# A change to a kernel

A Trainium2 kernel in Tile. Each change is traced through the code before it is run; then its result is given, and at the end why.

## The inputs

From the reference program:

~~~python
D_MODEL = 1024
BATCH = 1
SEQ = 256
DEPTH = 2
GRID_W = 64
CTX_LEN = 256
N_MIXERS = 3
N_LAYERS_A = (DEPTH + 2) // N_MIXERS
N_LAYERS_B = (DEPTH + 1) // N_MIXERS
N_LAYERS_C = DEPTH // N_MIXERS
N_MOD = 6
HEAD_DIM = 64
N_HEADS = D_MODEL // (2 * HEAD_DIM)
V_HEAD_DIM = 2 * HEAD_DIM
Q_BLOCK = 128
ROPE_THETA = 10000.0
D_FF = 4 * D_MODEL
HYENA_EMB_DIM = 33
HYENA_FILTER_ORDER = 64
HYENA_SHORT_WIDTH = 3
HYENA_DECAY_TARGET = 1e-2
HYENA_FAST_DECAY_PCT = 0.3
HYENA_SLOW_DECAY_PCT = 1.5
CONV_WIDTH = 31
NORM_EPS = 1e-6
LN_EPS = 1e-5
DEPTH_2 = 1
MIX = D_MODEL // 2
GM_CHUNK = 128
GM_GROUPS = 4
GM_GW = MIX // GM_GROUPS
CONV_WIDTH_2 = 4
LRU_BLOCKS = 8
LRU_BW = MIX // LRU_BLOCKS
LRU_C = 8.0
N_HEADS_2 = 8
HEAD_DIM_2 = MIX // N_HEADS_2
N_KV = 2
HPG = N_HEADS_2 // N_KV
CMP_LEN = 32
CMP_STRIDE = 16
SLC_LEN = 64
SLC_TOPN = 8
WIN = 512
NSA_Q = N_HEADS_2 * HEAD_DIM_2
NSA_KV = N_KV * HEAD_DIM_2
POOL_WINDOWS = (2, 4, 8, 16)
POOL_GROUPS = len(POOL_WINDOWS)
EPS = 1e-6
def setup_inputs(seed=0):
    out = dict(first_inputs(seed))
    for name, value in second_inputs(seed + 1).items():
        if name != "x":
            out[name + "_2"] = value
    return out
def setup_inputs(seed=0):
    import zlib
    import numpy as np
    out = dict(_drawn_inputs(seed))
    spreads = {}
    factors = {'hy_b_short': 2.827,
     'hy_b_out': 29.431,
     'gm_norm_g_2': 32.541,
     'gm_b_2': 27.744,
     'lru_ba_2': 64.0,
     'lru_bx_2': 51.35,
     'cmp_pe_2': 59.614,
     'pool_scale_2': 22.033,
     'router_b_group_2': 56.104,
     'router_b_expert_2': 42.949,
     'final_norm_g_2': 8.366,
     'attn_subln': 3.244,
     'hy_b_in': 4.776,
     'conv_b_2': 6.045,
     'lru_wa_2': 3.603,
     'norm2_g_2': 8.0}
    for name, (base, spread) in spreads.items():
        noise = np.random.default_rng([zlib.crc32(name.encode()), seed]).standard_normal(out[name].shape)
        drawn = base * np.exp(spread * noise) if base else spread * noise
        out[name] = jnp.asarray(drawn.astype(out[name].dtype))
    for name, factor in factors.items():
        out[name] = (out[name] * factor).astype(out[name].dtype)
    return out
~~~

## The kernel

This version passes the check below. Parts that the changes do not touch are left out, as marked.

~~~python
import math
from contextlib import ExitStack, nullcontext
from functools import partial
from itertools import chain, cycle
import numpy as np
import concourse.bass as bass
import concourse.tile as tile
from concourse import mybir
from concourse._compat import with_exitstack
F32 = mybir.dt.float32
F32R = mybir.dt.float32r
BF16 = mybir.dt.bfloat16
# ... lines 13 to 15 left out
AX = mybir.AxisListType
PSUM = bass.MemoryType.PSUM
D = 1024
# ... lines 19 to 21 left out
NPRE = 7
# ... lines 23 to 37 left out
    th = 2 * np.pi / 512 * (k + 0.5)
# ... lines 39 to 71 left out
    ww = (np.float32(2.0 * math.pi) * t.astype(np.float32) / np.float32(256)).astype(np.float32)
# ... lines 73 to 82 left out
    cols, at = [], {}
# ... lines 84 to 86 left out
        at[name] = (o, v.shape[1])
# ... lines 88 to 93 left out
        self.t, self.at = t, {n: [2 * i, 2 * i + 1] for i, n in enumerate(names)}
    def tile(self, shape, dtype, name):
        i = self.at[name].pop(0)
        self.at[name].append(i)
        return self.t[:, i * 512:i * 512 + 512]
class Kernel:
# ... lines 100 to 102 left out
        P = lambda name, bufs, **kw: ctx.enter_context(tc.tile_pool(name=name, bufs=bufs, **kw))
        self.cp = P("cp", 1)
        self.sp = P("sp", 4)
        self.raw_st = ExitStack()
        self.rawp = self.raw_st.enter_context(self.pool("rawp", 3, side="right"))
        self.half_st = ExitStack()
        self.hip = self.half_st.enter_context(self.pool("hip", 5))
        self.lop = self.half_st.enter_context(self.pool("lop", 5))
        self.acc = P("acc", 4, space=PSUM)
        self.psp = P("psp", 4, space=PSUM)
# ... lines 113 to 117 left out
    def pool(self, name, bufs=1, side=None):
        return self.tc.tile_pool(name=name, bufs=bufs, reuse_waits="tile", side=side)
    def ps(self):
        return self.psp.tile([128, 512], F32, name="ps")
# ... lines 122 to 134 left out
        return self.rawp.tile([128, 2048], F32, name="raw")
    def raw(self, src, pool=None):
        t = (pool or self.rawp).tile([128, 2048], F32, name="raw")
        n = src.shape[1] * (src.shape[2] if len(src.shape) == 3 else 1)
        v = t[:, 0:n]
        if len(src.shape) == 3:
            v = v.rearrange("p (a b) -> p a b", a=src.shape[1])
        self.nc.sync.dma_start(v, src)
        return t
    def split(self, hi, lo, src, scale=None, pin=lambda ins: ins):
        nc = self.nc
        if scale is None:
            pin(nc.scalar.activation(hi, src, AF.Copy))
            pin(nc.vector.tensor_sub(lo, src, hi.bitcast(F32)))
        else:
            nc.scalar.activation(hi, src, AF.Copy, scale=scale)
            nc.vector.scalar_tensor_tensor(lo, src, scale, hi.bitcast(F32), op0=ALU.mult, op1=ALU.subtract)
    def weight_parts(self, src, by, raw=None):
        raw = self.raw(src) if raw is None else raw
        a, b = src.shape[1], src.shape[2]
        rv = raw.rearrange("p (a b) -> p a b", a=a)
        def half(h, pin=lambda ins: ins):
            hi = self.hip.tile([128, 1024], F32R, name="whi")
            lo = self.lop.tile([128, 1024], F32R, name="wlo")
# ... lines 159 to 168 left out
    def weight(self, src, by, raw=None):
# ... lines 170 to 175 left out
    def small(self, n, name, p=128):
        return self.sp.tile([128, n], F32, name=name)
    def rstd(self, ss, n, name, scale=1.0 / D, eps=1e-6):
        r = self.small(n, name + "_r")
        self.nc.gpsimd.tensor_scalar(r, ss, scale, eps, op0=ALU.mult, op1=ALU.add)
# ... lines 181 to 196 left out
        ident = cp.tile([128, 128], F32, name="ident")
        nc.gpsimd.memset(ident, 1.0)
        nc.gpsimd.affine_select(ident, ident, pattern=[[1, 128]], base=0, channel_multiplier=-1,
                                compare_op=ALU.is_equal, fill=0.0)
# ... lines 201 to 213 left out
        self.ident = ident
        self.ones = cp.tile([128, 128], F32, name="ones")
        nc.vector.memset(self.ones, 1.0)
        self.mhalf = cp.tile([128, 16], F32, name="mhalf")
        nc.vector.memset(self.mhalf, -0.5)
        self.r0, self.r1, self.r2 = r0, r1, r2
        th = cp.tile([16, 128], F32, name="cth")
        nc.scalar.activation(th, rc, AF.Tanh, scale=0.5)
        nc.vector.scalar_tensor_tensor(th, th, 1.0, rc, op0=ALU.add, op1=ALU.mult)
        nc.vector.tensor_scalar(th, th, 0.5, None, op0=ALU.mult)
# ... lines 224 to 226 left out
        pt = self.ps()
# ... lines 228 to 255 left out
        ps = [self.ps() for _ in range(3)]
# ... lines 257 to 270 left out
        pt = self.ps()
# ... lines 272 to 279 left out
        pt = self.ps()
# ... lines 281 to 303 left out
            g = self.gp.tile([128, D], F32, name="gate")
# ... lines 305 to 351 left out
        for _ in range(n):
# ... lines 353 to 356 left out
        for _ in gen:
# ... lines 358 to 368 left out
    def norm_u(self, src, t, G, sh, hi, lo, col=0):
# ... lines 370 to 372 left out
    def norm_steps(self, src, t, G, sh, hi, lo, bank, pin, col=0):
        nc, tr = self.nc, self.tr
        cs = slice(col + t * 128, col + t * 128 + 128)
# ... lines 376 to 419 left out
        acc, gate = carry
        halves = [x for s in srcs for x in self.weight_parts(s, "k")]
        ww = [x() for x in halves[:early]]
        pin = self.tc.keep_in_program_order
        ps, yg, r = {}, {}, {}
# ... lines 425 to 429 left out
            junk = tr.tile([128, D], BF16, name="junk", bufs=2)
# ... lines 431 to 440 left out
        def cols(t, i):
            ts = slice(t * 128, t * 128 + 128)
            if i == 0:
                ps[t] = self.ps2()
            for kc in range(8):
                wh, wl = ww[2 * i + kc // 4]
                self.mm3(ps[t][:, i * 256:i * 256 + 256], hi[:, kc, ts], lo[:, kc, ts], wh[:, kc % 4, :], wl[:, kc % 4, :],
                         start=(i == 0 and kc == 0), stop=(kc == 7), skip_group_check=True)
# ... lines 449 to 457 left out
    def units(self, acc, us, first=False, last=False, tmajor=False, ts=(0, 1), hs=(0, 1)):
# ... lines 459 to 469 left out
    def proj_t(self, ps, w, hi, lo, cols=slice(0, 256)):
# ... lines 471 to 511 left out
        nc.vector.tensor_reduce(ls, lp, axis=AX.X, op=ALU.add)
# ... lines 513 to 664 left out
        gate = self.bg_until(0, 2)
# ... lines 666 to 743 left out
    def filters(self, pool, kf):
# ... lines 745 to 751 left out
        wo = self.rawp.tile([128, 2048], F32, name="raw")
# ... lines 753 to 756 left out
        for i in range(3):
# ... lines 758 to 766 left out
            mid = float(np.float32(np.floor((2 * math.pi - hi_) * 2 ** 21) / 2 ** 21))
# ... lines 768 to 779 left out
        draw = self.rawp.tile([128, 2048], F32, name="raw")
# ... lines 781 to 783 left out
        for half in range(2):
            hf = pool.tile([128, 2, 512], F32, name="hf")
# ... lines 786 to 817 left out
    def hyena(self, carry, kf):
# ... lines 819 to 822 left out
        with ExitStack() as st:
# ... lines 824 to 830 left out
            cols = self.passage(carry, self.bg_until(1, 1), self.mod[1, 0], uhi, ulo,
# ... lines 832 to 835 left out
            def table(name):
                thi = dp.tile([128, 2, 2, 256], F32R, name=name + "hi")
                tlo = dp.tile([128, 2, 2, 256], F32R, name=name + "lo")
# ... lines 839 to 860 left out
            def vx(half):
                for c2 in range(2):
# ... lines 863 to 870 left out
                    def turn(zs=zs, cs=slice(c2 * 256, c2 * 256 + 256)):
# ... lines 872 to 878 left out
                    if cc == 0:
# ... lines 880 to 884 left out
                        def first(sb=sb, conv=conv, turn=turn):
# ... lines 886 to 896 left out
                    for part in (1, 2):
                        ww = self.weight(srcs[part - 1], "c")
# ... lines 899 to 905 left out
            def x0s(c2):
                ww = self.weight(w[:, :, c2 * 256:c2 * 256 + 256], "c")
# ... lines 908 to 913 left out
            def dft(half, m, y=None):
                thi, tlo = tabs["dft"]
                cs = slice(half * 512, half * 512 + 512)
                if y is None:
                    y = [[dp.tile([128, 2, 512], F32R, name=f"y{n}{i}") for i in range(2)] for n in "hl"]
                yh, yl = y
# ... lines 920 to 934 left out
            def idft(half, y):
                thi, tlo = tabs["idft"]
                yh, yl = y
                res = []
                for c2 in range(2):
                    ps = self.ps()
                    for j in range(2):
                        cs = slice((c2 * 2 + j) * 128, (c2 * 2 + j) * 128 + 128)
# ... lines 943 to 981 left out
            gate = self.bg_until(1, 2)
        self.open_tr()
        return acc, gate
    def hybrid(self, carry):
# ... lines 986 to 990 left out
        with ExitStack() as st:
            pool = st.enter_context(self.pool("hb"))
            uhi, ulo = [self.up.tile([128, 8, 256], F32R, name="raw", bufs=2) for _ in range(2)]
# ... lines 994 to 996 left out
            self.gw = wp = Scratch(self.hby.tile([128, 2048], F32, name="raw"), ("g0", "g1"))
            ys = {b: self.hby.tile([128, 2, 4, 256], F32R, name="raw") for b in (0, 1)}
# ... lines 999 to 1027 left out
            for n, b in enumerate((3, 0, 1, 2)):
# ... lines 1029 to 1034 left out
                for dp in range(4):
                    ps = self.hproj(3864 + b * D + dp * 256)
                    th = mp.tile([128, 512], F32, name="mgth", bufs=2)
# ... lines 1038 to 1043 left out
                    yh, yl = ys[b]
                    wh, wl = wbr[dp % 2]
                    for i in range(2):
                        for k in range(4):
                            cs = slice(i * 128, i * 128 + 128)
# ... lines 1049 to 1069 left out
            hT = mg.rearrange("p a (b c) -> p (a b) c", b=2)
            todo = []
            for t, h in ((0, 0), (0, 1), (1, 0), (1, 1)):
                junk = mp.tile([128, 512], F32, name="mgth", bufs=2)
# ... lines 1074 to 1081 left out
    def hproj(self, col):
        w, uhi, ulo = self.hb
        ww = self.weight(w[:, :, col:col + 256], "c")
        ps = self.ps()
# ... lines 1086 to 1095 left out
        nc.scalar.activation(s, s, AF.Tanh, scale=GELU_C)
        nc.vector.scalar_tensor_tensor(out, s, 1.0, ps, op0=ALU.add, op1=ALU.mult)
    def flat_split(self, y, sl, src, scale=None):
        hi, lo = (t[:, sl, :].rearrange("p a b -> p (a b)") for t in y)
        self.split(hi, lo, src, scale)
    def nsa_in(self, pool):
# ... lines 1102 to 1104 left out
        ps = [self.ps() for _ in range(2)]
        for k4 in range(2):
            raw = self.raw(w[:, 4 * k4:4 * k4 + 4, 2048:2560])
            for h in range(2):
                whi = self.hip.tile([128, 1024], F32R, name="whi")
                wlo = self.lop.tile([128, 1024], F32R, name="wlo")
# ... lines 1111 to 1132 left out
    def nsa(self, pool, wp, y, qT, kv):
        nc, a = self.nc, self.a
        w, uhi, ulo = self.hb
        ident = self.ident
# ... lines 1137 to 1139 left out
        src = a["cmp_pe_2"][0].rearrange("c l d -> (c l) d")
# ... lines 1141 to 1151 left out
        pt = self.ps()
# ... lines 1153 to 1157 left out
        for c in range(2):
            w1 = self.rawp.tile([128, 2048], F32, name="raw")
# ... lines 1160 to 1163 left out
            kk = []
# ... lines 1165 to 1179 left out
        hid = pool.tile([32, 128], F32, name="hid")
        hv = hps[0:32, 0:128]
        nc.scalar.activation(hid, hv, AF.Square)
        nc.vector.tensor_scalar(hid, hid, 0.044715, 1.0, op0=ALU.mult, op1=ALU.add)
        nc.vector.tensor_mul(hid, hid, hv)
        nc.scalar.activation(hid, hid, AF.Tanh, scale=GELU_C)
        nc.vector.scalar_tensor_tensor(hid, hid, 1.0, hv, op0=ALU.add, op1=ALU.mult)
# ... lines 1187 to 1195 left out
        pt = self.ps()
# ... lines 1197 to 1213 left out
        pt = self.ps()
# ... lines 1215 to 1235 left out
        nc.vector.tensor_reduce(mx, ecf, axis=AX.X, op=ALU.max)
# ... lines 1237 to 1239 left out
        nc.vector.tensor_reduce(sm, ecf, axis=AX.X, op=ALU.add)
# ... lines 1241 to 1290 left out
        def turn(es):
# ... lines 1292 to 1321 left out
        for i in range(len(us) + 2):
# ... lines 1323 to 1330 left out
            if 0 <= i - 1 < len(us):
                eT[i - 1] = turn(es.pop(i - 1))
# ... lines 1333 to 1336 left out
    def lru(self, pool, wp, y):
# ... lines 1338 to 1359 left out
        for nm in ("lru_wa_2", "lru_wx_2"):
# ... lines 1361 to 1365 left out
            bd.append(t)
        f = lambda t: t.rearrange("p a b -> p (a b)")
        gs = {}
        def rest():
            for c2 in range(2):
# ... lines 1371 to 1384 left out
                for i in range(2):
# ... lines 1386 to 1391 left out
                    nc.scalar.activation(tr, pg[:, 0:256], AF.Tanh, scale=0.5, bias=hb[:, c:c + 1])
                    nc.scalar.activation(ti, pg[:, 256:512], AF.Tanh, scale=0.5, bias=hb[:, 4 + c:5 + c])
                    nc.scalar.activation(wt[:, i, :], tr, AF.Tanh, scale=sp2[:, c:c + 1], bias=sp2[:, c:c + 1])
# ... lines 1395 to 1410 left out
                self.flat_split(y, slice(2 * c2, 2 * c2 + 2), g, 0.5)
                yield
        xps = []
        for c2 in range(2):
# ... lines 1415 to 1417 left out
            nc.scalar.activation(xp[:, :, 3:259], ps.rearrange("p (a b) -> p a b", a=2), AF.Copy)
            xps.append(xp)
# ... lines 1420 to 1425 left out
    def gmlp(self, pool, wp, y, vps):
# ... lines 1427 to 1430 left out
        gb = pool.tile([128, 4, 128], F32, name="gb")
        nc.scalar.dma_start(gb.rearrange("p a b -> p (a b)"), self.bcast(0, a["gm_b_2"], 512))
# ... lines 1433 to 1438 left out
        def rest():
            ss = self.small(2, "vss")
            for t in range(2):
                self.gelu2(vg[:, t, :], vps[t], wp)
                sq = wp.tile([128, 512], F32, name="g0")
                nc.scalar.activation(sq, vg[:, t, :], AF.Square, accum_out=ss[:, t:t + 1])
            pt = self.psp.tile([128, 4, 128], F32, name="ps")
            for g in range(4):
                nc.tensor.transpose(pt[:, g, :], ws[:, g, :], self.ident)
            nc.vector.tensor_mul(wT, pt, tri[:, None, :].to_broadcast([128, 4, 128]))
            r = self.rstd(ss, 2, "vr", scale=0.25 / 512)
# ... lines 1450 to 1454 left out
            for c2 in range(2):
# ... lines 1456 to 1464 left out
                nc.vector.tensor_add(mx.rearrange("p (g t s) -> p g t s", g=2, t=2), pt.rearrange("p (g t s) -> p g t s", g=2, t=2),
                                     gb[:, 2 * c2:2 * c2 + 2, None, :].to_broadcast([128, 2, 2, 128]))
                nc.vector.tensor_mul(ug[c2], ug[c2], mx)
                self.flat_split(y, slice(2 * c2, 2 * c2 + 2), ug[c2], 0.5)
# ... lines 1469 to 1471 left out
        for c2 in range(2):
# ... lines 1473 to 1475 left out
            ug.append(g)
        yield gen
    def pool_mixer(self, pool, wp, y):
# ... lines 1479 to 1483 left out
        Z = 16
        xs = []
        def rest():
            for g in range(4):
                x = xs[g]
                cur = x
                for k in range(g + 1):
                    d = 1 << k
                    nxt = wp.tile([128, Z + 256], F32, name="pls", bufs=3)
                    nc.vector.tensor_add(nxt[:, d:], cur[:, d:], cur[:, 0:Z + 256 - d])
                    if k < g:
                        nc.vector.memset(nxt[:, 0:d], 0.0)
                    cur = nxt
# ... lines 1497 to 1502 left out
                self.split(y[0][:, g, :], y[1][:, g, :], pt[:, 0:256], scale=k2[:, 40 + g:41 + g])
                yield
        for c2 in range(2):
            ps = self.hproj(3352 + c2 * 256)
            for i in range(2):
                x = pool.tile([128, Z + 256], F32, name=f"plx{2 * c2 + i}")
                nc.gpsimd.memset(x[:, 0:Z], 0.0)
                nc.scalar.activation(x[:, Z:], ps[:, i * 256:i * 256 + 256], AF.Copy)
                xs.append(x)
        return self.side(rest())
    def moe_prefetch(self, n):
        w = self.moe_weights(0)
        srcs = [w[i][:, :, 1024 * j:1024 * j + 1024] for i in range(2) for j in range(4)]
        w = self.moe_weights(2)
        srcs += [w[i][:, :, 1024 * j:1024 * j + 1024] for i in range(2) for j in range(4)]
        for _ in range(n):
            if len(self.fetched) < NPRE + 3:
                t = (self.pre if len(self.fetched) < NPRE else self.hby).tile([128, 2048], F32, name="raw")
                self.fetched.append(self.raw2(srcs[len(self.fetched)], t))
    def raw2(self, src, t=None):
# ... lines 1523 to 1529 stand in the diff
            if src is not None:
                for i in range(2):
                    self.nc.sync.dma_start(t[i], src[:, i])
            return t
        if src is not None:
            self.nc.sync.dma_start(t.rearrange("p (e n) -> p e n", e=2), src)
        return [t[:, 0:1024], t[:, 1024:2048]]
    def fetch(self, src):
        return self.fetched.pop(0) if self.fetched else self.raw2(src)
    def router_load(self):
        nc, a = self.nc, self.a
        self.wr = wr = self.up.tile([128, 8, 20], F32, name="wr")
        nc.scalar.dma_start(wr[:, :, 0:4], a["router_w_group_2"][0].rearrange("(k p) n -> p k n", p=128))
        nc.scalar.dma_start(wr[:, :, 4:20], a["router_w_expert_2"][0].rearrange("(k p) n -> p k n", p=128))
        self.br = br = self.up.tile([128, 20], F32, name="br")
        nc.scalar.dma_start(br[:, 0:4], self.bcast(0, a["router_b_group_2"], 4))
        nc.scalar.dma_start(br[:, 4:20], self.bcast(0, a["router_b_expert_2"], 16))
        nc.vector.tensor_mul(wr, wr, self.k2[:, 48:56, None].to_broadcast([128, 8, 20]))
# ... lines 1548 to 1551 left out
        at = {"tri_lt": self.r1, "iota": self.r2[:, 0:64], "rank": self.r0[:, 0:36]}
        for n, dst in at.items():
            nc.scalar.dma_start(dst, self.c_dram(n))
        self.tri, self.iota, self.rank = at.values()
        self.rms = []
    def router_in(self, y, t, half, hT, junk):
        nc = self.nc
        h = self.h[:, t, half * 512:half * 512 + 512]
        if half == 0:
            self.ss = self.small(2, "ss")
            if t == 0:
                self.pr = self.ps()
        ss = self.ss
        nc.vector.tensor_add(h, y, h)
        nc.vector.tensor_tensor_reduce(junk, h, h, 1.0, 0.0, ALU.mult, ALU.add, accum_out=ss[:, half:half + 1])
        pt = self.ps()
        for i in range(4):
            nc.tensor.transpose(pt[:, i * 128:i * 128 + 128], h[:, i * 128:i * 128 + 128], self.ident)
        hv = hT[:, 4 * half:4 * half + 4, t * 128:t * 128 + 128]
# ... lines 1571 to 1574 left out
        if half:
            m = self.small(1, "sm")
            nc.gpsimd.tensor_tensor(m, ss[:, 0:1], ss[:, 1:2], op=ALU.add)
            self.rms.append(self.rstd(m, 1, "rs"))
# ... lines 1579 to 1584 left out
        def norm():
            nc.vector.scalar_tensor_tensor(self.lg[:, t], pr, self.rms[t], self.br, op0=ALU.mult, op1=ALU.add)
# ... lines 1587 to 1589 left out
        return [a["moe_w_gate_2"][0, e:e + 2].rearrange("e (p k) n -> p e (k n)", p=128),
                a["moe_w_up_2"][0, e:e + 2].rearrange("e (p k) n -> p e (k n)", p=128),
                a["moe_w_down_2"][0, e:e + 2].rearrange("e (k p) n -> p e k n", p=128)]
    def moe(self, yacc):
        nc, a, tc = self.nc, self.a, self.tc
        st = ExitStack()
        post = st.enter_context(self.pool("post"))
# ... lines 1597 to 1642 stand in the diff
        V.tensor_reduce(m, X, axis=AX.X, op=ALU.max)
        V.tensor_sub(ex, X, m[:, :, None].to_broadcast([128, 10, 4]))
        nc.scalar.activation(ex, ex, AF.Exp)
        V.tensor_mul(ex, ex, top)
        V.tensor_reduce(sm, ex, axis=AX.X, op=ALU.add)
        V.reciprocal(sm, sm)
        s5 = sm.rearrange("p (t s) -> p t s", t=2)
        V.tensor_mul(go, go, s5[:, :, 1:5])
        V.tensor_mul(go, go, s5[:, :, 0:1].to_broadcast([128, 2, 4]))
        V.tensor_mul(comb.rearrange("p t (g e) -> p t g e", g=4),
                     ex.rearrange("p (t s) e -> p t s e", t=2)[:, :, 1:5, :], gb)
        pn = self.ps()
        nc.tensor.matmul(pn[:, 0:16], self.ones, sel[:, 0], start=True, stop=False)
        nc.tensor.matmul(pn[:, 0:16], self.ones, sel[:, 1], start=False, stop=True)
        mxc = T("mxc")[:, 0:1]
        V.tensor_reduce(mxc, pn[:, 0:16], axis=AX.X, op=ALU.max)
        over = pool.tile([128, 1], I32, name="over")
        V.tensor_scalar(over, mxc, 64.5, None, op0=ALU.is_gt)
        self.dump("comb", comb)
# ... lines 1662 to 1668 stand in the diff
                    ps = self.ps()
                    for k in range(4):
                        r = 4 * h + k
                        nc.tensor.matmul(ps[:, k * 128:k * 128 + 128], self.ident[0:8, r:r + 1].to_broadcast([8, 128]),
                                         self.k1[0:8, :], start=True, stop=True)
                    self.evac(fg[:, h * 512:h * 512 + 512], ps)
# ... lines 1675 to 1702 stand in the diff
                wg, wu = [a[n][0, bass.ds(e, 1)].rearrange("o (p k) n -> p (o k) n", p=128)
                          for n in ("moe_w_gate_2", "moe_w_up_2")]
                wd = a["moe_w_down_2"][0, bass.ds(e, 1)].rearrange("o (k p) n -> p (o k) n", p=128)
# ... lines 1706 to 1755 stand in the diff
                if j:
# ... lines 1757 to 1793 stand in the diff
            if n == 0:
                th = wp.tile([128, 512], F32, name="th", bufs=1)
                nc.scalar.activation(th, ps, AF.Tanh, scale=0.5)
                nc.vector.scalar_tensor_tensor(th, th, 1.0, ps, op0=ALU.add, op1=ALU.mult)
        nc.vector.tensor_mul(th, th, gu[1])
        return th
    def moe_turn(self, th, hT):
        nc = self.nc
        pt = self.ps()
        for f in range(4):
            fs = slice(f * 128, f * 128 + 128)
            nc.tensor.transpose(pt[:, fs], th[:, fs], self.ident)
        self.evac(hT, pt)
        return hT.rearrange("p (a b) -> p a b", a=4)
    def moe_down(self, wp, hT, PT, cw, w, yacc):
        nc = self.nc
        ps = [self.ps() for _ in range(2)]
        for k in range(4):
            ww = w(k)
            for h in range(2):
                for e in range(2):
                    nc.tensor.matmul(ps[h][64 * e:64 * e + 64, :], hT[:, k, 64 * e:64 * e + 64],
# ... lines 1816 to 1851 stand in the diff
            self.gp = gp
            carry = self.layer0()
            self.setup_late()
            with self.pool("kfp") as kfp:
                self.open_tr()
                carry, kf = self.mlp(0, carry, kfp)
                carry = self.hyena(carry, kf)
            carry, _ = self.mlp(1, carry)
        yacc = self.hybrid(carry)
        self.moe(yacc)
# ... lines 1862 to 1874 left out
def kernel(**inputs):
# ... lines 1876 to 1879 left out
    for name in _INS:
        v = np.ascontiguousarray(inputs[name])
        arrays[f"in_{name}"] = v
        a[name] = nc.dram_tensor(f"in_{name}", v.shape, mybir.dt.from_np(v.dtype), kind="ExternalInput").ap()
    arrays["tables"] = _CONST
    cst = nc.dram_tensor("tables", _CONST.shape, F32, kind="ExternalInput").ap()
    out = nc.dram_tensor("out", (1, S, D), F32, kind="ExternalOutput").ap()
# ... lines 1887 to 1890 left out
~~~

## The check

Each version is built for the chip and then run in the instruction-level simulator with its race detector on. The run must end, and the outputs must be finite and agree with the reference within bounds. A version can fail by a data race, a semaphore race, a deadlock, NaN or inf, wrong values, a read of memory that it has not written, or a refusal by the build. The simulator fills memory that was never written with NaN and refuses most reads of bytes that still belong to an earlier tile. Tile gives a tile its slot at its first write; tiles of one tag take their slots in the order in which the code first writes them, while other ready work may be reordered; a deadlock over slots is found when the kernel is built.

## Change 1, to the kernel above

~~~diff
--- before.py
+++ after.py
@@ -1523,7 +1523,9 @@
         if t is None:
             p = next(self.ring)
             if p is self.hip:
-                t = [q.tile([128, 1024], F32, name=n) for q, n in ((self.hip, "whi"), (self.lop, "wlo"))]
+                t = [q.tile([128, 1024], F32, name=n) for q, n in ((p, "whi"), (self.lop, "wlo"))]
+            elif p is None:
+                t = [self.h[:, i] for i in range(2)]
             else:
                 t = p.tile([128, 2048], F32, name="raw", **({"bufs": 2} if p is self.up else {}))
         if isinstance(t, list):
@@ -1597,46 +1599,50 @@
         px = pool = st.enter_context(self.pool("moe"))
         wp = st.enter_context(self.pool("moew", 2))
         first = [self.hip] * 2 + [self.rawp] * 2 + [self.up] * 2
-        last = [self.rawp, post] + [self.hip] * 3
-        loop = [self.pre] * NPRE + [self.hby] * 3 + first[:-1] + last
+        last = [self.rawp, post, self.hip, None]
+        loop = [self.pre] * NPRE + [self.hby] * 3 + first[:-2] + last
         self.ring = chain(first + last, cycle(loop))
-        xt = [pool.tile([128, 1024], F32, name=f"xe{i}") for i in range(2)]
+        xt = [pool.tile([128, 2048], F32, name="xe")]
         tri, iota, rank, lg = self.tri, self.iota, self.rank, self.lg
         sel = pool.tile([128, 2, 16], F32, name="sel")
         comb = pool.tile([128, 2, 16], F32, name="comb")
         slot = pool.tile([128, 2, 16], F32, name="slot")
         V = nc.vector
-        for t in range(2):
-            nc.scalar.activation(self.h[:, t], self.h[:, t], AF.Copy, scale=self.rms[t])
+        thi, tlo = [[q.tile([128, D], F32R, name=n) for _ in range(2)] for q, n in ((self.hip, "whi"), (self.lop, "wlo"))]
+        self.moe_t = list(zip(thi, tlo))
+        self.split(thi[0], tlo[0], self.h[:, 0], scale=self.rms[0])
+        nc.scalar.activation(thi[1], self.h[:, 1], AF.Copy, scale=self.rms[1])
+        pin = tc.keep_in_program_order
         T = lambda n, *s: px.tile([128, 10] + list(s), F32, name="r_" + n)
         X = lg.rearrange("p t (s e) -> p (t s) e", e=4)
         m, sm = T("m"), T("sm")
         buf = wp.tile([128, 512], F32, name="th", bufs=1)
         d = buf[:, 0:160].rearrange("p (s i j) -> p s i j", s=10, i=4)
         rk, ex, top = (buf[:, o:o + 40].rearrange("p (s e) -> p s e", s=10) for o in (160, 200, 240))
-        V.tensor_tensor(d, X[:, :, None, :].to_broadcast([128, 10, 4, 4]), X[:, :, :, None].to_broadcast([128, 10, 4, 4]),
-                        op=ALU.subtract)
+        pin(V.tensor_tensor(d, X[:, :, None, :].to_broadcast([128, 10, 4, 4]),
+                            X[:, :, :, None].to_broadcast([128, 10, 4, 4]), op=ALU.subtract))
         d16 = d.rearrange("p s i j -> p s (i j)")
-        V.tensor_tensor(d16, d16, rank[:, None, 0:16].to_broadcast([128, 10, 16]), op=ALU.is_gt)
-        V.tensor_reduce(rk, d, axis=AX.X, op=ALU.add)
+        pin(V.tensor_tensor(d16, d16, rank[:, None, 0:16].to_broadcast([128, 10, 16]), op=ALU.is_gt))
+        pin(V.tensor_reduce(rk, d, axis=AX.X, op=ALU.add))
         r4 = rk.rearrange("p (t s) e -> p t s e", t=2)
         go = px.tile([128, 2, 4], F32, name="r_go")
         t4 = top.rearrange("p (t s) e -> p t s e", t=2)
-        V.tensor_scalar(go, r4[:, :, 0, :], 0.5, None, op0=ALU.is_lt)
+        pin(V.tensor_scalar(go, r4[:, :, 0, :], 0.5, None, op0=ALU.is_lt))
         gb = go[:, :, :, None].to_broadcast([128, 2, 4, 4])
-        V.scalar_tensor_tensor(sel.rearrange("p t (g e) -> p t g e", g=4), r4[:, :, 1:5, :], 1.5, gb,
-                               op0=ALU.is_lt, op1=ALU.mult)
+        pin(V.scalar_tensor_tensor(sel.rearrange("p t (g e) -> p t g e", g=4), r4[:, :, 1:5, :], 1.5, gb,
+                                   op0=ALU.is_lt, op1=ALU.mult))
+        pin(V.scalar_tensor_tensor(tlo[1], self.h[:, 1], self.rms[1], thi[1].bitcast(F32), op0=ALU.mult, op1=ALU.subtract))
         pn = self.ps()
         nc.tensor.matmul(pn[:, 0:32], tri, sel.rearrange("p t n -> p (t n)"), start=True, stop=False, skip_group_check=True)
         nc.tensor.matmul(pn[:, 16:32], self.ones, sel[:, 0], start=False, stop=True, skip_group_check=True)
         sf = slot.rearrange("p t n -> p (t n)")
-        V.scalar_tensor_tensor(sf, pn[:, 0:32], 1.0, sel.rearrange("p t n -> p (t n)"), op0=ALU.add, op1=ALU.mult)
+        pin(V.scalar_tensor_tensor(sf, pn[:, 0:32], 1.0, sel.rearrange("p t n -> p (t n)"), op0=ALU.add, op1=ALU.mult))
         cols = lambda x, e, n: [x[:, :, i:i + 1] for i in range(e, e + n)]
-        gather = lambda e, p, **kw: self.moe_gather(wp, p, slot[:, :, e:e + 2], cols(comb, e, 2), **kw)
+        gather = lambda e, p, **kw: self.moe_gather(wp, p, slot[:, :, e:e + 4], cols(comb, e, 4), **kw)
         pair = self.fetch
         gate = self.ps()
         w = self.moe_weights(0)[0]
-        nxt = gather(0, xt[0], mid=lambda x, j: self.moe_part(gate, x, j, pair(w[:, :, 1024 * j:1024 * j + 1024])))
+        nxt = gather(0, xt[0], mid=lambda x, j: self.moe_part(gate, x, 0, j, pair(w[:, :, 1024 * j:1024 * j + 1024])))
         turn = nxt.pop()
         V.tensor_tensor(t4, r4, rank[:, 16:36].rearrange("p (s e) -> p s e", s=5)[:, None].to_broadcast([128, 2, 5, 4]),
                         op=ALU.is_lt)
@@ -1662,7 +1668,9 @@
         self.dump("slot", slot)
         for e in range(0, 16, 2):
             w = self.moe_weights(e)
-            xs = nxt
+            if e % 4 == 0:
+                xs = nxt
+            i = e % 4 // 2
             if e == 14:
                 fg = xt[0]
                 for h in range(2):
@@ -1675,28 +1683,32 @@
             down = lambda: self.moe_down(wl, hid, *way, lambda k: pair(v[2][:, :, k, :]), yacc)
             if e == 14:
                 down()
-            th = self.moe_up(wp, xs[0], lambda n, j: pair(w[n][:, :, 1024 * j:1024 * j + 1024]), gate)
+            th = self.moe_up(wp, xs[0], i, lambda n, j: pair(w[n][:, :, 1024 * j:1024 * j + 1024]), gate)
             gate = None
             if turn:
                 turn()
                 turn = None
             if e == 2:
+                xt.append(self.up.tile([128, 2048], F32, name="raw", bufs=2))
                 wl = Scratch(self.up.tile([128, 2048], F32R, name="raw", bufs=2), ("yeh", "yel"))
-            if e < 14:
-                nxt = gather(e + 2, xt[e % 4 == 0])
+            if e % 4 == 2 and e < 14:
+                nxt = gather(e + 2, xt[e % 8 < 4])
                 nxt.pop()()
             if 0 < e < 14:
                 down()
-            hid = self.moe_turn(th, wp.tile([128, 512], F32, name="hT", bufs=3))
-            way, v = xs[1:3], w
+            hid = self.moe_turn(th, wp.tile([128, 512], F32, name="hT") if e < 14 else fg[:, 1024:1536])
+            way, v = (xs[1][i], xs[2][i]), w
+        pieces = ((0, 512), (512, 256), (768, 256))
         out = []
-        for h in range(2):
-            for j in range(2):
-                t = self.raw2(None)
-                for k in range(2):
-                    nc.sync.dma_start(t[k].rearrange("p (e n) -> p e n", e=2),
-                                      w[2][:, :, 2 * j + k, h * 512:h * 512 + 512])
-                out.append(t)
+        for c, n in pieces:
+            wk = []
+            for _ in range(n // 256):
+                for t in self.raw2(None):
+                    t = t.rearrange("p (k e n) -> p k e n", e=2, n=n)
+                    for k in range(t.shape[1]):
+                        nc.sync.dma_start(t[:, k], w[2][:, :, len(wk), c:c + n])
+                        wk.append(t[:, k])
+            out.append(wk)
         rv = nc.values_load(over[0:1, 0:1], min_val=0, max_val=1)
         with tc.If(rv > 0):
             with tc.For_i(0, 16, 1) as e:
@@ -1706,50 +1718,71 @@
                 for off in (64, 192):
                     x, PT, CW, turn = self.moe_gather(wp, xt[1], slot[:, :, 0:1], cols(comb, 0, 1) * 2, (off, off + 64))
                     turn()
-                    two = lambda src: [self.raw(src, self.pre)[:, 0:1024]] * 2
-                    th = self.moe_up(wp, x, lambda n, j: two((wg, wu)[n][:, 2 * j:2 * j + 2, :]))
-                    hf = self.moe_turn(th, wp.tile([128, 512], F32, name="hT", bufs=3))
-                    self.moe_down(wl, hf, PT, CW, lambda k: two(wd[:, k:k + 1, :]), yacc)
+                    two = lambda src: [self.raw(src)[:, 0:1024]] * 2
+                    th = self.moe_up(wp, x, 0, lambda n, j: two((wg, wu)[n][:, 2 * j:2 * j + 2, :]))
+                    hf = self.moe_turn(th, wp.tile([128, 512], F32, name="hT"))
+                    self.moe_down(wl, hf, PT[0], CW[0], lambda k: two(wd[:, k:k + 1, :]), yacc)
                 for x in (slot, comb):
                     nxt = wp.tile([128, 512], F32, name="th", bufs=1)[:, 0:32].rearrange("p (t n) -> p t n", t=2)
                     nc.vector.tensor_copy(nxt, x)
                     nc.vector.tensor_copy(x[:, :, 0:15], nxt[:, :, 1:16])
-        ss = self.small(4, "sso")
+        ss = self.sp.tile([128, 3, 2], F32, name="ssf", bufs=1)
         y = self.raw2(None)
-        for h in range(2):
+        for i, ((c, n), wk) in enumerate(zip(pieces, out)):
             ps = self.ps()
             for k in range(4):
                 for e in range(2):
-                    nc.tensor.matmul(ps[64 * e:64 * e + 64, :], hid[:, k, 64 * e:64 * e + 64],
-                                     out[2 * h + k // 2][k % 2][:, e * 512:e * 512 + 512],
+                    nc.tensor.matmul(ps[64 * e:64 * e + 64, 0:n], hid[:, k, 64 * e:64 * e + 64], wk[k][:, e],
                                      start=(k == 0), stop=(k == 3), skip_group_check=True)
-            self.moe_add(wl, ps, h, *way, yacc)
-            self.final(yacc, h, y, ss, fg[:, h * 512:h * 512 + 512], wp)
+            cs = slice(c % 512, c % 512 + n)
+            self.moe_add(wl, ps[:, 0:n], c // 512, *way, yacc, cs)
+            for t in range(2):
+                junk = wp.tile([128, 512], F32, name="hT")
+                nc.scalar.activation(junk[:, 0:n], yacc[t][c // 512][:, cs], AF.Square, scale=1.0 / 32,
+                                     accum_out=ss[:, i, t:t + 1])
+            for t in range(2):
+                nc.vector.tensor_mul(y[t][:, c:c + n], yacc[t][c // 512][:, cs], fg[:, c:c + n])
+            if i == 0:
+                nc.gpsimd.tensor_scalar(ss[:, 0], ss[:, 0], 1e-6, None, op0=ALU.add)
+            else:
+                nc.gpsimd.tensor_tensor(ss[:, i], ss[:, i], ss[:, i - 1], op=ALU.add)
+        nc.gpsimd.tensor_tensor(ss[:, 2], ss[:, 2], self.mhalf[:, 0:2], op=ALU.pow)
+        o = self.out[0].rearrange("(t p) d -> p t d", p=128)
+        for t, q in enumerate((nc.sync, nc.scalar)):
+            r = ss[:, 2, t:t + 1]
+            nc.vector.tensor_scalar(y[t][:, 0:512], y[t][:, 0:512], r, None, op0=ALU.mult)
+            nc.scalar.activation(y[t][:, 512:1024], y[t][:, 512:1024], AF.Copy, scale=r)
+            q.dma_start(o[:, t], y[t])
         st.close()
     def moe_gather(self, wp, x, slots, combs, offs=None, mid=None):
         nc = self.nc
         iota = self.iota
-        P = wp.tile([128, 2, 2, 64], F32, name="P")
+        n = len(combs)
+        P = wp.tile([128, 2, n, 64], F32R, name="P")
         if offs:
             for t in range(2):
-                for i in range(2):
+                for i in range(n):
                     nc.vector.tensor_scalar(P[:, t, i, :], iota, float(offs[i]), slots[:, t], op0=ALU.add, op1=ALU.is_equal)
         else:
+            pin = self.tc.keep_in_program_order if mid else lambda ins: ins
             for t in range(2):
-                nc.vector.tensor_tensor(P[:, t], iota[:, None, :].to_broadcast([128, 2, 64]),
-                                        slots[:, t, :, None].to_broadcast([128, 2, 64]), op=ALU.is_equal)
-        x = x.rearrange("p (k n) -> p k n", k=8)
+                pin(nc.vector.tensor_tensor(P[:, t], iota[:, None, :].to_broadcast([128, n, 64]),
+                                            slots[:, t, :, None].to_broadcast([128, n, 64]), op=ALU.is_equal))
+        x = x[:, 0:n * 512].rearrange("p (k n s) -> p k n s", k=8, n=n)
         for k2 in range(5 if mid else 4):
             if mid and k2 > 1:
                 mid(x, k2 - 2)
             if k2 == 4:
                 mid(x, 3)
                 break
-            pt = self.psp.tile([128, 2, 128], F32, name="ps")
+            pt = self.psp.tile([128, 2, n, 64], F32, name="ps")
             for j in range(2):
                 k = 2 * k2 + j
+                m = 0
                 for t in range(2):
-                    nc.tensor.matmul(pt[:, j], self.h[:, t, k:D:8], P[:, t], start=(t == 0), stop=(t == 1))
+                    for src in self.moe_t[t]:
+                        nc.tensor.matmul(pt[:, j], src[:, k:D:8], P[:, t], start=(m == 0), stop=(m == 3))
+                        m += 1
             for j in range(2):
                 k = 2 * k2 + j
                 g = self.g2[:, k:k + 1]
@@ -1757,37 +1790,42 @@
                     nc.vector.tensor_scalar(x[:, k], pt[:, j], g, None, op0=ALU.mult)
                 else:
                     nc.scalar.activation(x[:, k], pt[:, j], AF.Copy, scale=g)
-        if offs:
-            pT = wp.tile([128, 2, 2, 64], F32R, name="P").rearrange("p a b c -> p (a b c)")
-            cw = self.small(1, "ssp")
-        else:
-            pT = wp.tile([128, 256], F32R, name="PT", bufs=3)
-            cw = self.sp.tile([128, 1], F32, name="cw", bufs=3)
+        PT, CW = [], []
         def turn():
-            pt = self.ps()
-            for t in range(2):
-                nc.tensor.transpose(pt[:, t * 128:t * 128 + 128], P[:, t].rearrange("p a b -> p (a b)"), self.ident)
-            for j in range(2):
+            for i in range(0, n, 2):
+                pt = self.ps()
+                Pf = P.bitcast(F32)
                 for t in range(2):
-                    nc.tensor.matmul(pt[64 * j:64 * j + 64, 256:257], P[:, t, j], combs[j][:, t],
-                                     start=(t == 0), stop=(t == 1), skip_group_check=True)
-            nc.scalar.activation(pT, pt[:, 0:256], AF.Copy)
-            nc.vector.tensor_scalar(cw, pt[:, 256:257], 0.5, None, op0=ALU.mult)
-        return [x, pT, cw, turn]
-    def moe_part(self, ps, x, j, ww):
+                    nc.tensor.transpose(pt[:, t * 128:t * 128 + 128], Pf[:, t, i:i + 2].rearrange("p a b -> p (a b)"),
+                                        self.ident)
+                for j in range(2):
+                    for t in range(2):
+                        nc.tensor.matmul(pt[64 * j:64 * j + 64, 256:257], Pf[:, t, i + j], combs[i + j][:, t],
+                                         start=(t == 0), stop=(t == 1), skip_group_check=True)
+                if offs:
+                    pT = wp.tile([128, 2, 2, 64], F32R, name="P").rearrange("p a b c -> p (a b c)")
+                else:
+                    pT = wp.tile([128, 256], F32R, name="PT", bufs=4)
+                nc.scalar.activation(pT, pt[:, 0:256], AF.Copy)
+                cw = self.small(1, "ssp") if offs else self.sp.tile([128, 1], F32, name="cw", bufs=4)
+                nc.vector.tensor_scalar(cw, pt[:, 256:257], 0.5, None, op0=ALU.mult)
+                PT.append(pT)
+                CW.append(cw)
+        return [x, PT, CW, turn]
+    def moe_part(self, ps, x, i, j, ww):
         for kk in range(2):
             k = 2 * j + kk
             for e in range(2):
-                self.nc.tensor.matmul(ps[64 * e:64 * e + 64, :], x[:, k, 64 * e:64 * e + 64], ww[e][:, kk * 512:kk * 512 + 512],
+                self.nc.tensor.matmul(ps[64 * e:64 * e + 64, :], x[:, k, 2 * i + e, :], ww[e][:, kk * 512:kk * 512 + 512],
                                       start=(k == 0), stop=(k == 7), skip_group_check=True)
-    def moe_up(self, wp, x, w, gate=None):
+    def moe_up(self, wp, x, i, w, gate=None):
         nc = self.nc
         gu = []
         for n in range(2):
             if n or gate is None:
                 ps = self.ps()
                 for j in range(4):
-                    self.moe_part(ps, x, j, w(n, j))
+                    self.moe_part(ps, x, i, j, w(n, j))
             else:
                 ps = gate
             gu.append(ps)
@@ -1816,36 +1854,14 @@
                                      ww[e][:, h * 512:h * 512 + 512], start=(k == 0), stop=(k == 3), skip_group_check=True)
         for h in range(2):
             self.moe_add(wp, ps[h], h, PT, cw, yacc)
-    def moe_add(self, wp, ps, h, PT, cw, yacc):
+    def moe_add(self, wp, ps, h, PT, cw, yacc, cs=slice(0, 512)):
         nc = self.nc
-        yh = wp.tile([128, 512], F32R, name="yeh")
-        yl = wp.tile([128, 512], F32R, name="yel")
+        yh, yl = (wp.tile([128, 512], F32R, name=n)[:, 0:cs.stop - cs.start] for n in ("yeh", "yel"))
         self.split(yh, yl, ps, scale=cw)
         for t in range(2):
             lt = PT[:, t * 128:t * 128 + 128]
-            nc.tensor.matmul(yacc[t][h], lt, yh, start=False, stop=True, skip_group_check=True)
-            nc.tensor.matmul(yacc[t][h], lt, yl, start=False, stop=True, skip_group_check=True)
-    def final(self, yacc, h, x, ss, g, wp):
-        nc = self.nc
-        for t in range(2):
-            junk = wp.tile([128, 512], F32, name="hT", bufs=3)
-            nc.scalar.activation(junk, yacc[t][h], AF.Square, scale=1.0 / 32, accum_out=ss[:, 2 * h + t:2 * h + t + 1])
-        for t in range(2):
-            nc.vector.tensor_mul(x[t][:, h * 512:h * 512 + 512], yacc[t][h], g)
-        if h == 0:
-            nc.gpsimd.tensor_scalar(ss[:, 0:2], ss[:, 0:2], 1e-6, None, op0=ALU.add)
-        if h:
-            o = self.out[0].rearrange("(t p) d -> p t d", p=128)
-            for t in range(2):
-                r = ss[:, 2 + t:3 + t]
-                nc.gpsimd.tensor_tensor(r, r, ss[:, t:t + 1], op=ALU.add)
-                nc.gpsimd.tensor_tensor(r, r, self.mhalf[:, 0:1], op=ALU.pow)
-                if t:
-                    nc.scalar.activation(x[t], x[t], AF.Copy, scale=r)
-                    nc.scalar.dma_start(o[:, t], x[t])
-                else:
-                    nc.vector.tensor_scalar(x[t], x[t], r, None, op0=ALU.mult)
-                    nc.sync.dma_start(o[:, t], x[t])
+            nc.tensor.matmul(yacc[t][h][:, cs], lt, yh, start=False, stop=True, skip_group_check=True)
+            nc.tensor.matmul(yacc[t][h][:, cs], lt, yl, start=False, stop=True, skip_group_check=True)
     def build(self):
         self.setup()
         with self.pool("gp", 2) as gp:
~~~

### Trace

1. The hunks, in order.
- `raw2`: a ring entry `None` yields `self.h[:, 0]` and `self.h[:, 1]` as a weight buffer.
- Ring: `last` and `loop` are shortened. `xt` becomes one [128, 2048] tile. Two `whi` and two `wlo` F32R tiles become `moe_t`, the split of `h * rms`. Router DVE ops are pinned.
- `gather` takes four experts. `xt[1]` comes from `up`/`raw` at e == 2. `hT` drops to 2 bufs, and the last `hid` is `fg[:, 1024:1536]`.
- Final down weights load in three column pieces. The `If` body loads into `rawp`. `final` is inlined with `ssf` [128, 3, 2].
- `moe_gather`: `P` is F32R [128, 2, n, 64], PSUM tile [128, 2, n, 64], four matmuls a group, `PT` and `cw` 4 bufs.
- `moe_part` and `moe_up` index `x[:, k, 2 * i + e, :]`. `moe_add` takes `cs`.

2. Ring count. Each expert pair but the last makes 4 + 4 + 4 = 12 `pair` calls. `fetched` holds NPRE + 3 = 10, if the prefetch calls, which are left out, fill it. Order of calls: gate 0 (4), up 0 (4), then at e = 2 `moe_up` (8), then down 0 (4).
- Calls 1 to 10 use `fetched`.
- `first` is ring 1 to 6, calls 11 to 16: hip, hip, rawp, rawp, up, up. These are the rest of e = 2's `moe_up`.
- `last` is ring 7 to 10, calls 17 to 20: rawp, post, hip, None, for down 0.
- `loop` has 7 + 3 + 4 + 4 = 18 entries.

3. Slots of `whi`/`wlo`, 5 each. `thi` holds two to the last gather, which is inside the `If`. The ring takes three per turn: two from `first`, one from `last`. 2 + 3 = 5. Each ring tile is read by the matmuls that follow its load and then released, so three rotating slots suffice.

4. Slots of `up`/`raw`, 2 bufs. Ring 5 and 6 are read inside `moe_up` at e = 2. The lines `xt.append(...)` and `wl = Scratch(...)` come after that. First writes: `xt[1]` by `gather(4, xt[True])`, then `wl` by `moe_add` in `down()`. Both then live to the end. Does the ring ask for `up` again? `loop` uses `first[:-2]` = hip, hip, rawp, rawp, so it does not. No third tenant arises.

5. `h` as a weight buffer. Is it still needed when ring 10 overwrites it? Its printed readers in `moe` are the two activations and the two `scalar_tensor_tensor` ops that form `thi`/`tlo`. The gather reads `self.moe_t[t]` now. The DMA `dma_start(t[i], src[:, i])` writes the same tile, so Tile orders it after those reads. The removed in-place scaling of `h` is replaced by `scale=self.rms[t]` in the split. The end of the kernel reads `yacc`, not `h`.

6. Is `tlo[1]` written before its first read? The pinned `scalar_tensor_tensor(tlo[1], ...)` stands before `gather(0, ...)`, and `thi[1]` is written by the activation above it. The pinned DVE chain needs only `lg`, `rank`, `thi[1]` and `pn`. `pn` needs `sel`, which comes earlier in the chain, so no cycle forms.

7. Gather with n = 4. `pt` is 2·4·64·4 = 2048 bytes, one bank. Group j = 0 writes columns 0 to 255 with m = 0 to 3, and `start` only at m = 0. Group j = 1 starts after it. The Trainium skill, "PSUM — Partial Sum Buffer", states that a first matmul clears the bits and leaves the data, and that matmuls complete in program order. The j = 0 sum is therefore finished and intact. Both operands are F32R; the moving one has 256 columns, or 128 in the `If`. `P` is written by a DVE op with F32R output, and its values are 0 or 1.

8. `x` buffers and indices. The view is k = 8, n = 4, s = 2048/32 = 64.

| e | choice | buffer | experts |
|---|---|---|---|
| before loop | `xt[0]` | `xt[0]` | 0 to 3 |
| 2 | `2 % 8 < 4` true | `xt[1]` | 4 to 7 |
| 6 | false | `xt[0]` | 8 to 11 |
| 10 | true | `xt[1]` | 12 to 15 |

At e = 14, `fg = xt[0]` is overwritten at 0 to 1023. Its experts 8 to 11 were last read at e = 10, and `xs[0]` is `xt[1]`. `hid` at 1024 to 1535 is disjoint from the gain columns. `i` is 0 at e = 0, 4, 8, 12 and 1 otherwise, which matches `PT[i]` built from experts i·2, i·2 + 1. At e = 0 `turn()` fills the lists before `xs[1][i]` is taken.

9. `PT`/`cw` with 4 slots. Tiles 0, 1 come at e = 0, tiles 2, 3 at e = 2, tiles 4, 5 at e = 6. Tile 0 is last read by the down at e = 2, tile 1 by the down at e = 4, both before e = 6. At e = 10 tiles 6, 7 need tiles 2, 3 free: down at e = 6 and e = 8. Tile 7 lives past the `If`, where `pT` uses tag `P` instead. There `P` and `pT` fill the 2 slots.

10. `hT` with 2 slots. `hid` of e is read by the down at e + 2, before the next `moe_turn`. At e = 14 `down()` runs first, and the last `hid` sits in `fg`. Both slots are free for `hf` and for the six `junk` tiles.

11. Ring at the tail. Pair calls: 96 − 4 = 92, so ring calls 82, loop calls 72 = 4·18 exactly. The four `raw2(None)` take `pre` ×4 and `y` takes the fifth `pre`. The `If` body now draws on `rawp`, whose three ring tiles were released by the `moe_up` matmuls of e = 14. This disagrees with nothing: the last four loop entries feed `moe_up` at e = 14, since `down()` ran first.

12. Pieces. n = 512: two `raw2` calls, two halves each, k extent 1024/(2·512) = 1, four `wk`. n = 256: one call, two halves, extent 2, four `wk`. The source `w[2][:, :, len(wk), c:c + n]` is [128, 2, n], equal to `t[:, k]`. `cs` is 0:512, 0:256, 256:512 with bank index 0, 1, 1. Piece 2 adds into `yacc[t][1][:, 256:512]` with `start=False`, while ScalarE and VectorE read columns 0 to 255 of that bank. They are one tile on different engines, and Tile serialises same-bank pairs within a tensor.

13. Final norm. `ss[:, i, t]` is written by `accum_out` before each Pool add. ss0 gets eps, ss1 += ss0, ss2 += ss1, then the power −0.5 from `mhalf[:, 0:2]`. All 1024 columns of `y[t]` are written, scaled in two halves, then stored.

14. Space per partition. `xe` stays 8192 bytes. `P` grows from 2·1024 to 2·2048 (+2048), `PT` +1024, `hT` −2048, `ssf` and `cw` under 100. Net growth is about 1 KiB; the total cannot be formed, as other allocations are left out.

15. Weighing. Slots balance in `hip`, `lop`, `up` and `pre`, and the indices agree on every trip. The open risks are build-side: about 1 KiB more SBUF, `P.bitcast(F32)` as a matmul operand, and multi-dimensional PSUM outputs. The Trainium skill does not say that any of these is refused. The riskiest new access is the DMA into `self.h`, closed by the gather's `for src in self.moe_t[t]`, which leaves no later reader of the old contents. The forecast is a pass, with a build refusal as the next most likely.

Verdict before the run: it passes the check (chance of passing: 70 in 100).

### Result

The version passed the check.

## Why change 1 passed

A near version deadlocked:

~~~text
DeadlockException: Deadlock detected!
Tile raw_12499 (needed by I-12425, BassTileConditionalBlock from kernel.py::1707) is waiting for a slot of tag 'raw' (without tag= or offset=, a tile's tag is its name) of pool 'pre' (bufs=7); only 4 of that tag's slots are held (by raw_12399, raw_12402, raw_12405, raw_12408), but this control-flow block can't start until as many are free as its body uses.
If the tiles on a line above must be live at the same time, raise bufs= for their tag or give some of them another tag.
  line 1902, in kernel: with tile.TileContext(nc) as tc:
~~~

From that version to this one (the hunks that bear on the fault; 6 others are left out):

~~~diff
--- before.py
+++ after.py
@@ -1598,5 +1600,5 @@
         wp = st.enter_context(self.pool("moew", 2))
         first = [self.hip] * 2 + [self.rawp] * 2 + [self.up] * 2
-        last = [self.rawp, post] + [self.hip, self.lop]
+        last = [self.rawp, post, self.hip, None]
         loop = [self.pre] * NPRE + [self.hby] * 3 + first[:-2] + last
         self.ring = chain(first + last, cycle(loop))
@@ -1696,12 +1699,15 @@
             hid = self.moe_turn(th, wp.tile([128, 512], F32, name="hT") if e < 14 else fg[:, 1024:1536])
             way, v = (xs[1][i], xs[2][i]), w
+        pieces = ((0, 512), (512, 256), (768, 256))
         out = []
-        for h in range(2):
-            for j in range(2):
-                t = self.raw2(None)
-                for k in range(2):
-                    nc.sync.dma_start(t[k].rearrange("p (e n) -> p e n", e=2),
-                                      w[2][:, :, 2 * j + k, h * 512:h * 512 + 512])
-                out.append(t)
+        for c, n in pieces:
+            wk = []
+            for _ in range(n // 256):
+                for t in self.raw2(None):
+                    t = t.rearrange("p (k e n) -> p k e n", e=2, n=n)
+                    for k in range(t.shape[1]):
+                        nc.sync.dma_start(t[:, k], w[2][:, :, len(wk), c:c + n])
+                        wk.append(t[:, k])
+            out.append(wk)
         rv = nc.values_load(over[0:1, 0:1], min_val=0, max_val=1)
         with tc.If(rv > 0):
@@ -1713,5 +1719,5 @@
                     x, PT, CW, turn = self.moe_gather(wp, xt[1], slot[:, :, 0:1], cols(comb, 0, 1) * 2, (off, off + 64))
                     turn()
-                    two = lambda src: [self.raw(src, self.pre)[:, 0:1024]] * 2
+                    two = lambda src: [self.raw(src)[:, 0:1024]] * 2
                     th = self.moe_up(wp, x, 0, lambda n, j: two((wg, wu)[n][:, 2 * j:2 * j + 2, :]))
                     hf = self.moe_turn(th, wp.tile([128, 512], F32, name="hT"))
~~~

The tightest place is the `tc.If` block. The rule comes from the message, which puts it for this block and tag `raw` of pool `pre`: this control-flow block can't start until as many of that tag's slots are free as its body uses.

The ring serves 92 − 10 = 82 calls. After the first 10, 72 = 4·18 remain, so `cycle(loop)` is back at its start and the four `self.raw2(None)` loads before the `If` take `pre`. They are read only after the block. In the near version the body loaded with `self.raw(src, self.pre)`. The message shows 4 of 7 slots held (raw_12399 to raw_12408, likely those loads), and the 3 free ones were too few for I-12425.

This version has `two = lambda src: [self.raw(src)[:, 0:1024]] * 2`, which draws on `rawp`. Its three ring tiles, loop entries 13 to 15 counted from 1, are read by `moe_up` at e = 14 and released, so all 3 slots are free.

The passing kernel also had `self.raw(src, self.pre)`. There `first + last` had 11 entries and `loop` had 20, so 71 loop calls left the ring 11 entries in. The four loads took hip, rawp, rawp and up, and `pre` held nothing across the block. A run on the chip: not run.

The trace in hindsight. Step 6's "needs only" is too narrow: the pinned ops also read `self.h[:, 1]`, `self.rms[1]` and `iota`, all written earlier in the code, so its finding of no cycle stands. Step 11 decided it: 72 = 4·18 puts the tail loads in `pre`, and the `If` body draws on a freed `rawp`. It did not state the rule that a block needs its slots free at entry, and step 15 ranked the DMA into `self.h` as riskiest, while the near run points to the `If` body's pool.

The pass settles step 15's build doubts: the added space of about 1 KiB, `P.bitcast(F32)` and the multi-dimensional PSUM outputs were accepted. Step 2 rested on left-out prefetch calls; the message's four held `pre` tiles agree with it. Steps 4, 12 and 14 rested on left-out allocations of `up`, `yacc` and the other pools.

To carry over. When a change alters the length of a buffer ring ahead of a `tc.If` block, recount which pool the tiles that live across the block land in. Then check that the block's body does not draw on a tag whose slots those tiles hold, unless as many of them are still free as the body uses.
